# A change to a kernel

A Trainium2 kernel in raw Bass. Each change is traced through the code before it is run; then its result is given, and at the end why.

## The inputs

From the reference program:

~~~python
D_MODEL = 1024
BATCH = 1
SEQ = 256
DEPTH = 2
GRID_W = 64
CTX_LEN = 256
N_MIXERS = 3
N_MOD = 9
FFN_HIDDEN = 256 * ((8 * D_MODEL + 767) // 768)
FFN_RESIDUAL = 0.5
DN_HEAD_DIM = 128
DN_HEADS = D_MODEL // DN_HEAD_DIM
DN_CONV = 5
DN_CHUNK = 64
SWA_HEAD_DIM = 64
SWA_HEADS = D_MODEL // SWA_HEAD_DIM
SWA_KV_HEADS = SWA_HEADS // 4
WINDOW = 128
ATTN_BLOCK = 128
RET_HEADS = 4
RET_QK_DIM = D_MODEL // RET_HEADS
RET_V_DIM = 2 * RET_QK_DIM
RET_CHUNK = 128
ROPE_BASE = 10000.0
EPS = 1e-6
DEPTH_2 = 1
MEM_LEN = 256
NEG_INF = -1e30
CONV_DIM = D_MODEL
CONV_KERNEL = 31
SSD_INNER = 2 * D_MODEL
SSD_HEAD_DIM = 64
SSD_HEADS = SSD_INNER // SSD_HEAD_DIM
SSD_GROUPS = 4
SSD_STATE = 128
SSD_CONV = 4
SSD_CHUNK = 128
SSD_XBC = SSD_INNER + 2 * SSD_GROUPS * SSD_STATE
ATTN_HEADS = 16
ATTN_KV_HEADS = 4
ATTN_HEAD_DIM = 64
ATTN_DIM = ATTN_HEADS * ATTN_HEAD_DIM
ATTN_KV_DIM = ATTN_KV_HEADS * ATTN_HEAD_DIM
ATTN_WINDOW = 128
REL_BUCKETS = 32
REL_MAX_DIST = 128
XATTN_HEADS = 4
def setup_inputs(seed=0):
    out = dict(first_inputs(seed))
    for name, value in second_inputs(seed + 1).items():
        if name != "x":
            out[name + "_2"] = value
    return out
def setup_inputs(seed=0):
    import zlib
    import numpy as np
    out = dict(_drawn_inputs(seed))
    spreads = {}
    factors = {'norm_g': 5.744,
     'dn_o_gain': 8.0,
     'swa_q_gain': 8.0,
     'swa_k_gain': 8.0,
     'swa_sink': 8.0,
     'rel_table_2': 28.777,
     'norm_mix_2': 4.604,
     'gate_bias_2': 31.88,
     'conv_dw_b_2': 31.827,
     'conv_ln_g_2': 39.525,
     'conv_ln_b_2': 184.73,
     'ssd_conv_b_2': 32.759,
     'ssd_D_2': 200.0,
     'ssd_norm_g_2': 30.564,
     'attn_q_norm_2': 8.0,
     'attn_k_norm_2': 8.0,
     'attn_sinks_2': 200.0,
     'norm_xattn_2': 8.0,
     'norm_mem_2': 8.0,
     'xattn_q_norm_2': 8.0,
     'xattn_k_norm_2': 8.0,
     'norm_mlp_2': 14.176}
    for name, (base, spread) in spreads.items():
        noise = np.random.default_rng([zlib.crc32(name.encode()), seed]).standard_normal(out[name].shape)
        drawn = base * np.exp(spread * noise) if base else spread * noise
        out[name] = __import__('jax').numpy.asarray(drawn.astype(out[name].dtype))
    for name, factor in factors.items():
        out[name] = (out[name] * factor).astype(out[name].dtype)
    return out
~~~

## The kernel

This version passes the check below. Parts that the changes do not touch are left out, as marked.

~~~python
from contextlib import ExitStack
import concourse.bass as bass
from concourse import mybir
F32 = mybir.dt.float32
F32R = mybir.dt.float32r
ACT = mybir.ActivationFunctionType
ALU = mybir.AluOpType
AX_X = mybir.AxisListType.X
P = 128
D = 1024
KT = D // P
CTX, LAT = 256, 256
TOK = CTX + LAT
# ... lines 14 to 21 left out
CHUNKS = TOK // P
BLK, SMALL = 32, 5
# ... lines 24 to 30 left out
    def mark(self, *names):
        self.count += 1
        for name in names:
            assert self.steps.setdefault(name, self.count) == self.count, f"two steps are called {name}"
        return self.sem, 1
    def after(self, *name):
        if name not in self.steps:
            assert not self.counted, f"nothing makes {name}"
            return self.sem, 1
        return self.sem, self.steps[name]
# ... lines 41 to 75 left out
        self.PE, self.AC, self.DV, self.PO = (
            Progress(sem(name), steps.setdefault(name, {}), counted)
            for name in ("pe_done", "act_done", "dve_done", "pool_done"))
# ... lines 79 to 88 left out
        self.B = [ctx.enter_context(nc.psum_tensor(f"bank{b}", [P, BANK], F32)) for b in range(4)]
        self.upper = ctx.enter_context(nc.psum_tensor("upper_banks", [P, 4 * BANK], F32))
        self.B += [self.upper[:, b * BANK:(b + 1) * BANK] for b in range(4)]
        self.C = {}
# ... lines 93 to 101 left out
        self.mod, self.scale, self.gate = f("mod", 288), f("scale", 2, 3, 16), f("gate", 2, 3, 16)
        self.rms, self.rr = f("rms", 96), f("rr", 96)
# ... lines 104 to 112 left out
        at = self.at
# ... lines 114 to 119 left out
        self.sil, self.sq = f("silus", 120, 2, TOK), f("squares", 120, 2, TOK)
# ... lines 121 to 140 left out
        self.vnew, self.vnd, self.S = ([f(f"dn_{n}{d}", 120 + m + .5 * d, P) for d in range(2)] for m, n in enumerate(("vnew", "vnd", "state")))
        self.osq, self.ostat = f("dn_osq", 124, TOK), f("dn_ostat", 123, 32)
        self.rope, self.window = f("rope", 124, 2, LAT), f("window", 126, 2, TOK)
# ... lines 144 to 146 left out
        self.rt1, self.cols1 = f("swa_turned", 88, 2, TOK), f("swa_cols", 115, 2, 8, 4)
# ... lines 148 to 162 left out
        self.cme, self.st = f("ssd_cme", 10, 3, 2, P), f("ssd_st", 15, 2, P)
# ... lines 164 to 167 left out
        self.xsq = f("cross_squares", 116, 2, LAT)
        self.mem, self.mem_hi, self.mem_lo = f("mem", 64, KT, LAT), r("mem_hi", 72, KT, LAT), r("mem_lo", 48, KT, LAT)
        self.xk, self.xv, self.xq = f("cross_k", 88, KT, LAT), f("cross_v", 96, 2, D), f("cross_q", 24, KT, LAT)
        self.xo_hi, self.xo_lo = r("cross_o_hi", 32, KT, LAT), r("cross_o_lo", 40, KT, LAT)
        self.xsc, self.xpt, self.xcols = f("cross_scores", 108, 4, 256), f("cross_pt", 112, 2, 256), f("cross_cols", 114, 4, 8)
        self.mh_hi, self.mh_lo = r("hidden2_hi", 24, 4 * KT, LAT), r("hidden2_lo", 56, 4 * KT, LAT)
        self.relu, self.square = f("relus", 88, 4, LAT), f("relu_squares", 92, 4, LAT)
# ... lines 175 to 198 left out
    u, at = k.F.base[stream] + tile // per, tile % per * width
# ... lines 200 to 202 left out
def linear(k, pe, st, stream, n_tiles, depth, x, tokens, freed, ready=None, first=1, beside=None, banks=4):
# ... lines 204 to 207 left out
        mm = three(nc, k.B[n % banks][:, 0:tokens], w, x(d), d == 0, d == depth - 1)
# ... lines 209 to 236 left out
def linear_halves(k, pe, st, stream, n_tiles, depth, x, freed, norm, beside=None):
# ... lines 238 to 241 left out
        mm = three(nc, k.B[n][:, half_tokens(c)], w, [a[:, half_tokens(c)] for a in x(d)], d == 0 and c == 0, d == depth - 1)
# ... lines 243 to 297 left out
        src = k.sqs if n is None else k.sq[:, n % 2]
        for at in (2 * c, 2 * c + 1):
# ... lines 300 to 306 left out
    for at in (2 * c, 2 * c + 1):
        mm = k.nc.tensor.transpose(ck(k.B[5], at), k.rr[:, at:at + 1].to_broadcast([P, P]), k.C["ident"])
    mm.then_inc(*k.PE.mark((norm, "spread", c)))
def out_halves_pe(k, pe, st, stream, depth, x, freed, ready, norm, first=1):
    late = LATE[norm]
    linear(k, pe, st, stream, late[0], depth, x, TOK, freed, ready, first=first)
# ... lines 313 to 322 left out
    for at, (n, c, d) in enumerate(back):
# ... lines 324 to 333 left out
    mm = three(k.nc, late_bank(k, norm, n, c), w, [a[:, half_tokens(c)] for a in x(d)], d == 0 and n == LATE[norm][0], d == depth - 1)
# ... lines 335 to 341 left out
def late_act(k, act, norm, stream, parts):
    late, base = LATE[norm], k.F.base[stream]
    rms = lambda c: slice(2 * c, 2 * c + 2)
    def square(n, c):
        act.wait_ge(*k.DV.after(norm, "ev", n, c))
        if c == 0:
            act.wait_ge(*k.DV.after(norm, "sum", n - 2))
        k.nc.scalar.activation(k.sq[:, n % 2, half_tokens(c)], k.X[:, n, half_tokens(c)], ACT.Square).then_inc(*k.AC.mark((norm, "sq", n, c)))
# ... lines 350 to 353 left out
    def high(d, c):
        act.wait_ge(*k.DV.after(norm, "scaled", d, c))
        k.nc.scalar.activation(k.n_hi[:, d, half_tokens(c)], scaled_at(k, d), ACT.Identity,
                               bias=parts[c][3](d)).then_inc(*k.AC.mark((norm, "hi", d, c)))
# ... lines 358 to 380 left out
def late_dve(k, dve, st, norm, gate, parts):
# ... lines 382 to 387 left out
    def inverse(c):
        dve.wait_ge(*k.AC.after(norm, "rms", c))
        r = slice(2 * c, 2 * c + 2)
        nc.vector.reciprocal(k.rr[:, r], k.rms[:, r]).then_inc(*k.DV.mark((norm, "r", c)))
# ... lines 392 to 437 left out
        mm = nc.tensor.matmul(k.B[7][:, 8 * m:8 * m + 8], k.pieces[:, m * P:(m + 1) * P], k.C["sel"], start=True, stop=True)
# ... lines 439 to 451 left out
    at = slice(4 * u - 12, 4 * u + 4)
# ... lines 453 to 480 left out
    first = a if p == 0 else min(rows_until(st, p - 2) + ROW_LANDS - 1 if p >= 2 else a + ROW_LANDS - 1, b)
# ... lines 482 to 508 left out
def stat_pe(k, pe, st, d, tokens, bank=4):
    pe.wait_ge(*k.AC.after(st, "sq", d))
    for c in range(tokens // P):
        mm = k.nc.tensor.matmul(ck(k.B[bank], c), k.sq[:, d % 2, c * P:(c + 1) * P], k.C["ones"],
                                start=d == 0 and c == 0, stop=d == KT - 1, skip_group_check=True)
    mm.then_inc(*k.PE.mark((st, "stat", d)))
def busy_pe(k, n, bank=6):
    for _ in range(n):
        k.nc.tensor.matmul(k.B[bank][:, 0:256], k.C["ident"], k.C["cond_pack"][:, 0:256], start=True, stop=True)
def sums_pe(k, pe, st, tokens):
    for last, src in ((0, k.sqs), (1, k.sq[:, (KT - 1) % 2])):
# ... lines 520 to 523 left out
        if not last and st not in QUIET:
            busy_pe(k, 1)
    mm.then_inc(*k.PE.mark((st, "stat", KT - 1)))
def sums_act(k, act, st, d, src, ready):
# ... lines 528 to 531 left out
    to = k.sq[:, d % 2, 0:tokens] if d else k.sqs[:, 0:tokens]
# ... lines 533 to 539 left out
def rms_act(k, act, st, tokens, bank=4):
# ... lines 541 to 545 left out
def spread_pe(k, pe, st, tokens, bank=5):
    if st not in QUIET:
# ... lines 548 to 550 left out
        mm = k.nc.tensor.transpose(k.B[bank][:, c * P:(c + 1) * P], k.rr[:, c:c + 1].to_broadcast([P, P]), k.C["ident"])
    mm.then_inc(*k.PE.mark((st, "spread")))
    if st not in QUIET:
        busy_pe(k, BUSY[tokens])
BUSY = {TOK: 7, LAT: 4}
def norm_act(k, act, st, work, hi, parts):
    for d in range(KT):
        for n, (a, b, scale, shift) in enumerate(parts):
            act.wait_ge(*k.DV.after(st, "scaled", d, n))
            k.nc.scalar.activation(hi(d)[:, a:b], work(d)[:, a:b], ACT.Identity,
                                   bias=shift(d) if shift else 0.0).then_inc(*k.AC.mark((st, "hi", d, n)))
# ... lines 562 to 565 left out
def norm_scaled_dve(k, dve, st, d, src, work, parts, bank=5):
    if d == 0:
        dve.wait_ge(*k.PE.after(st, "spread"))
    for n, (a, b, scale, shift) in enumerate(parts):
# ... lines 570 to 572 left out
    for n, (a, b, scale, shift) in enumerate(parts):
# ... lines 574 to 581 left out
        if d and st in MODULATED:
# ... lines 583 to 587 left out
    if st in MODULATED:
# ... lines 589 to 593 left out
def modulated(k, l, n, first=0):
# ... lines 595 to 633 left out
        if st in ROWS:
# ... lines 635 to 645 left out
def out_pe(k, pe, st, stream, depth, x, tokens, freed, ready, stat=None, first=1, beside=None, late=False):
    def after(n):
        if beside is not None:
            beside(n)
    linear(k, pe, st, stream, KT, depth, x, tokens, freed, ready, first=first, beside=after)
    if stat and not late:
        sums_pe(k, pe, stat, tokens)
def out_act(k, act, st, stream, depth, tokens, stat=None, first=1):
# ... lines 654 to 657 left out
def out_dve(k, dve, st, tokens, gate=None, stat=None):
    nc = k.nc
    first = TOK - tokens
# ... lines 661 to 667 left out
            nc.vector.tensor_tensor(x, x, k.B[n % 4][:, 0:tokens], ALU.add).then_inc(*k.DV.mark((st, "ev", n)))
# ... lines 669 to 674 left out
    if stat in LATE:
# ... lines 676 to 686 left out
    nc, st = k.nc, "dn"
# ... lines 688 to 704 left out
                mm = nc.tensor.transpose(k.B[5][:, c * 32:(c + 1) * 32], k.abt[0:32, c * P:(c + 1) * P], k.C["ident"][0:32, 0:32])
# ... lines 706 to 724 left out
    nc, st = k.nc, "dn"
    B, dg, tmp = k.B, k.dg, k.ab_tmp
# ... lines 727 to 783 left out
    nc, st = k.nc, "dn"
    B, dg, tmp, C = k.B, k.dg, k.ab_tmp, k.C
# ... lines 786 to 823 left out
        mm = k.nc.tensor.matmul(ck(bank, c), lhs[:, c, :], rhs[:, c, :], start=True, stop=True)
# ... lines 825 to 834 left out
        for rows, to in which:
# ... lines 836 to 840 left out
        mm = k.nc.tensor.matmul(bank[to, c * 64:c * 64 + 64], lhs(c), rhs(c), start=True, stop=True)
# ... lines 842 to 844 left out
        mm = k.nc.tensor.transpose(ck(bank, c), src(c), k.C["ident"])
# ... lines 846 to 862 left out
    for bank, rhs, name, d in ((k.B[6], kh, "kk", 0), (k.B[7], qh, "kq", 1)):
# ... lines 864 to 908 left out
        mm = nc.tensor.matmul(ck(k.B[2 + d], c), k.Y[d][:, c, :], k.vtok[i % 2][:, c, :], start=c == 0, stop=True,
                              skip_group_check=True)
# ... lines 911 to 983 left out
def heads_pool(k, pool):
    nc = k.nc
    ident = k.level[:, 2 * SMALL, :].unsqueeze(1).to_broadcast([P, CHUNKS, BLK])
# ... lines 987 to 1027 left out
def heads_act(k, act):
# ... lines 1029 to 1045 left out
    def ys(i, d):
# ... lines 1047 to 1050 left out
        for c in range(CHUNKS):
            nc.scalar.activation(k.ps[d][:, c, :], k.Y[d][:, c, :], ACT.Identity,
                                 scale=column(dg["eg_neg"], (d * 4 + c) * 8 + i)).then_inc(*k.AC.mark(*([("head", i, "ys", d)] if c == 3 else [])))
# ... lines 1054 to 1072 left out
    for i in range(DN_HEADS + 1):
        levels, after = i < DN_HEADS, i + 1 < DN_HEADS
        for s in range(1, LAST + 1):
# ... lines 1076 to 1093 left out
            if t is not None and t < CHUNKS - 1:
                for d in range(2):
# ... lines 1096 to 1101 left out
                    nc.scalar.activation(k.vnd[d][:], k.vnew[d][:], ACT.Identity,
                                         scale=column(dg["ekd"], (d * 4 + c) * 8 + i - 1)).then_inc(*k.AC.mark(("head", i - 1, "vnd", t, d)))
# ... lines 1104 to 1259 left out
HEAD = 64
# ... lines 1261 to 1269 left out
def small_stat_pe(k, pe, st, name, n, chunks, sel, bank, at):
    if name == "q":
        pe.wait_ge(*(k.AC.after(st, "q rms", n - 1) if n else k.AC.after(st, "k rms", 1)))
    pe.wait_ge(*k.AC.after(st, name + " sq", n))
    for c in range(chunks):
        mm = k.nc.tensor.matmul(k.B[bank][:, at + 2 * c:at + 2 * c + 2], k.sq[:, n % 2, c * P:(c + 1) * P], sel,
                                start=True, stop=True)
    mm.then_inc(*k.PE.mark((st, name + " stat", n)))
def small_spread_pe(k, pe, st, name, n, chunks, bank, col, to):
# ... lines 1279 to 1283 left out
    mm.then_inc(*k.PE.mark((st, name + " spread", n)))
def window_project_pe(k, pe, w, norm, before):
    nc, st, x = k.nc, w.st, w.x
    kt, qt = w.n_tokens // P, LAT // P
    sel = k.C["sel64"]
    def key_norm(n):
        small_stat_pe(k, pe, st, "k", n, kt, sel, 4, 8 * n)
    def key_spread(n):
        if n:
            pe.wait_ge(*k.DV.after(st, "k normed", n - 1))
# ... lines 1294 to 1329 left out
    def turn(n):
        pe.wait_ge(*k.DV.after(st, "k normed", n))
        if n:
# ... lines 1333 to 1343 stand in the diff
        if w.rope and 1 <= n < 3:
            if n == 1:
# ... lines 1346 to 1356 stand in the diff
    def q_spread(n):
        if n == 0:
            pe.wait_ge(*k.DV.after(st, "k normed", 1))
        if n:
            pe.wait_ge(*k.DV.after(st, "q normed", n - 1))
# ... lines 1362 to 1374 stand in the diff
    def square(name, n, tile):
        tokens = tile.shape[-1]
        if name == "k" or n >= 2:
            if name == "q" or n >= 2:
# ... lines 1379 to 1385 stand in the diff
        scale, eps = (1.0 / HEAD, "eps") if name == "k" else (1.0, "eps_width")
        nc.scalar.activation(k.rms[:, at:at + width], k.B[4][:, at:at + width], ACT.Sqrt, scale=scale,
                             bias=k.C[eps]).then_inc(*k.AC.mark((st, name + " rms", n)))
    feed_act(k, act, k.F.ahead(w.streams[0], 2 * KT))
    for n in range(2):
        act.wait_ge(*k.PE.after(st + " k", "acc", n))
        nc.scalar.activation(w.keys[:, n, :], k.B[n][:, 0:w.n_tokens], ACT.Copy).then_inc(*k.AC.mark((st, "k", n)))
        square("k", n, w.keys[:, n, :])
# ... lines 1394 to 1396 left out
    for c in range(kt):
        act.wait_ge(*k.PE.after(st, "v"))
        nc.scalar.activation(w.v[:, c, :], k.B[w.vbank + c // 2][:, c % 2 * 256:c % 2 * 256 + 256], ACT.Copy).then_inc(*k.AC.mark((st, "v", c)))
# ... lines 1400 to 1407 stand in the diff
            band_act(k, act)
    root("q", KT - 1, 16 + 4 * (KT - 1), 2 * qt)
def window_project_dve(k, dve, w, fill=lambda n: None):
    nc, st, C = k.nc, w.st, k.C
    kt, qt = w.n_tokens // P, LAT // P
    def inverse(name, n, at, width):
        dve.wait_ge(*k.AC.after(st, name + " rms", n))
        nc.vector.reciprocal(k.rr[:, at:at + width], k.rms[:, at:at + width]).then_inc(*k.DV.mark((st, name + " r", n)))
# ... lines 1416 to 1429 stand in the diff
        dve.wait_ge(k.rope_landed, 32)
    for n in range(KT + 3):
# ... lines 1432 to 1445 stand in the diff
    return a, b, (b - a) // P
def half(t, hh):
    return t[hh * HEAD:(hh + 1) * HEAD]
def blk(b):
    return slice(b * P, (b + 1) * P)
def window_heads_pe(k, pe, w):
    nc, st = k.nc, w.st
    q_done = "q roped" if w.rope else "q normed"
    def scores(n, b):
# ... lines 1455 to 1459 left out
        for hh in range(2):
            x = 2 * b + hh
            if n:
                pe.wait_ge(*k.DV.after(st, "max", n - 1, x))
            nc.tensor.matmul(k.B[x][:, 0:e - a], half(w.q, hh)[:, n, blk(b)], half(w.keys, hh)[:, n // 4, a:e], start=True,
                             stop=True).then_inc(*k.PE.mark((st, "score", n, x)))
    def turned(n, x):
# ... lines 1467 to 1470 left out
        for t in range(kt):
            mm = nc.tensor.transpose(k.B[4 + x % 2][:, blk(t)], w.sc[:, n % 2, x, blk(t)], k.C["ident"])
        mm.then_inc(*k.PE.mark((st, "pT", n, x)))
# ... lines 1474 to 1479 stand in the diff
            pe.wait_ge(*k.DV.after("conv", CONV_APART))
        for hh in range(2):
            pe.wait_ge(*k.AC.after(st, "pt", n, 2 * b + hh))
        for t in range(kt):
            for hh in range(2):
                at = (2 * (n // 4) + hh) * HEAD
                mm = nc.tensor.matmul(half(k.B[6 + n % 2], hh)[:, blk(b)], w.v[:, a // P + t, at:at + HEAD], w.pt[:, 2 * b + hh, blk(t)],
# ... lines 1487 to 1493 stand in the diff
        turned(n, 1)
        scores(n + 1, 1)
# ... lines 1496 to 1500 left out
def window_heads_act(k, act, w):
    nc, st = k.nc, w.st
    nm, sums, es, tot, rt, sk = ([w.cols[:, p, m, :] for p in range(2)] for m in range(6))
    def exp(n, x):
# ... lines 1505 to 1508 left out
        s = w.sc[:, n % 2, x, 0:b - a]
        nc.scalar.activation(s, s, ACT.Exp, scale=-1.0, bias=nm[n % 2][:, x:x + 1],
                             accum_out=sums[n % 2][:, x:x + 1]).then_inc(*k.AC.mark((st, "exp", n, x)))
    def sink(n):
# ... lines 1513 to 1515 left out
        nc.scalar.activation(es[n % 2], sk[n % 2], ACT.Exp).then_inc(*k.AC.mark((st, "es", n)))
    def copy_p(n, x):
# ... lines 1518 to 1523 left out
        nc.scalar.activation(w.pt[:, x, 0:b - a], k.B[4 + x % 2][:, 0:b - a], ACT.Copy).then_inc(*k.AC.mark((st, "pt", n, x)))
    def out_high(n):
# ... lines 1526 to 1528 left out
        nc.scalar.activation(w.o_hi[:, n, :], k.B[6 + n % 2][:, 0:LAT], ACT.Copy).then_inc(*k.AC.mark((st, "o hi", n)))
# ... lines 1530 to 1543 left out
def window_heads_dve(k, dve, w, mask):
    nc, st = k.nc, w.st
    nm, sums, es, tot, rt, sk = ([w.cols[:, p, m, :] for p in range(2)] for m in range(6))
    def maximum(n, x):
        if n >= KT:
            return
        hh, b = COMBOS[x]
        a, e, kt = keys_of(w, x)
# ... lines 1552 to 1558 stand in the diff
        a, e, kt = keys_of(w, x)
        s = w.sc[:, n % 2, x, 0:e - a]
        nc.vector.tensor_scalar(s, s, rt[n % 2][:, x:x + 1], None, ALU.mult).then_inc(*k.DV.mark((st, "p", n, x)))
# ... lines 1562 to 1564 left out
        dve.wait_ge(*k.AC.after(st, "o hi", n))
        nc.vector.tensor_tensor(w.o_lo[:, n, :], k.B[6 + n % 2][:, 0:LAT], w.o_hi[:, n, :].bitcast(F32), ALU.subtract).then_inc(*k.DV.mark((st, "o lo", n)))
# ... lines 1567 to 1572 stand in the diff
        maximum(n, 3)
        dve.wait_ge(*k.DV.after(st, "max", n, 3))
        nc.vector.tensor_tensor(sk[p].rearrange("p (b h) -> p b h", b=2), nm[p].rearrange("p (b h) -> p b h", b=2),
                                w.sink[:, 2 * n:2 * n + 2].unsqueeze(1).to_broadcast([P, 2, 2]), ALU.subtract).then_inc(*k.DV.mark((st, "sk", n)))
# ... lines 1577 to 1579 left out
        nc.vector.tensor_tensor(tot[p], sums[p], es[p], ALU.add).then_inc(*k.DV.mark((st, "tot", n)))
        dve.wait_ge(*k.DV.after(st, "tot", n))
        nc.vector.reciprocal(rt[p], tot[p]).then_inc(*k.DV.mark((st, "rt", n)))
# ... lines 1583 to 1606 left out
def long_conv(k, dve):
    nc, w = k.nc, k.C["conv_dw_w"]
    for at in range(KT):
# ... lines 1610 to 1614 left out
        nc.vector.tensor_scalar(y, x, w[:, at, CONV - 1:CONV], k.C["conv_dw_b"][:, at:at + 1], ALU.mult,
                                ALU.add).then_inc(*k.DV.mark(("conv", at, CONV - 1)))
        yield
        for j in reversed(range(CONV - 1)):
            a = CONV - 1 - j
            dve.wait_ge(*k.DV.after("conv", at, j + 1))
            nc.vector.scalar_tensor_tensor(y[:, a:LAT], x[:, 0:LAT - a], w[:, at, j:j + 1], y[:, a:LAT], ALU.mult,
                                           ALU.add).then_inc(*k.DV.mark(("conv", at, j)))
# ... lines 1623 to 1648 left out
def gates_act(k, act):
    for n in range(24):
        feed_act(k, act, k.F.ahead("w_gate", (n + 1) * KT))
        act.wait_ge(*k.PE.after("gates", "acc", n))
        k.nc.scalar.activation(k.gates[:, n, :], k.B[n % 4][:, 0:LAT], ACT.Sigmoid,
                               bias=k.C["gate_bias"][:, n:n + 1]).then_inc(*k.AC.mark(("gates", "ev", n)))
# ... lines 1655 to 1689 left out
def beside_dve(k, dve, j):
    bank = k.B[2][:, 0:LAT]
# ... lines 1692 to 1742 left out
def xbc_act(k, act):
# ... lines 1744 to 1747 left out
    for n in range(24):
# ... lines 1749 to 1766 left out
        if 13 <= n < 17:
            for d in (2 * n - 26, 2 * n - 25):
                act.wait_ge(*k.DV.after("ln", "normed", d))
                nc.scalar.activation(k.cv[:, d, :], k.cv[:, d, :], ACT.Silu, scale=k.C["conv_ln_g"][:, d:d + 1],
                                     bias=k.C["conv_ln_b"][:, d:d + 1]).then_inc(*k.AC.mark(("ln", "silu", d)))
# ... lines 1772 to 1897 left out
def ssd_heads_act(k, act):
    nc, sg = k.nc, k.sg
    def first(j):
# ... lines 1901 to 1905 left out
        for x, (hh, c) in enumerate(SSD_COMBOS):
            col = c * 32 + 2 * j + hh
            at = c * P + hh * 64
            nc.scalar.activation(k.xdt[:, j % 3, c, hh, :], k.B[3 + j % 2][:, at:at + 64], ACT.Identity,
                                 scale=sg["dt"][:, col:col + 1]).then_inc(*k.AC.mark(*([("ssd", "xdt", j)] if x == 3 else [])))
# ... lines 1911 to 1919 left out
    def square(j):
        act.wait_ge(*k.PO.after("ssd", "y2", j))
        if j >= 2:
            act.wait_ge(*k.PE.after("ssd", "stat", j - 2))
        nc.scalar.activation(k.sq[:, j % 2, 0:LAT], k.z2[:, j, :], ACT.Square).then_inc(*k.AC.mark(("ssd", "sq", j)))
# ... lines 1925 to 2077 left out
def mix_pe(k, pe):
    out_pe(k, pe, "mix", "w_mix", KT, both2(k), LAT, lambda n: k.DV.after("mix", "ev", n - 4) if n >= 4 else k.AC.after("cross k", "ev", 4 + n),
           lambda d: k.PO.after("merged", "lo", d), stat="norm xattn", first=4, late=True,
           beside=lambda n: cross_stat_pe(k, pe, "cross k", KT - 6 + n) if n in (4, 5) else None)
def cross_vq_pe(k, pe):
# ... lines 2083 to 2097 left out
            if names:
                mm.then_inc(*k.PE.mark(*names))
# ... lines 2100 to 2154 stand in the diff
        act.wait_ge(*k.PE.after("cross v", e))
        for c in range(2):
# ... lines 2157 to 2180 stand in the diff
            mm = nc.tensor.matmul(k.B[x % 4][:, 0:256], k.xq[:, 2 * h + e, blk(b)], k.xk[:, 2 * h + e, :], start=e == 0, stop=e == 1)
        mm.then_inc(*k.PE.mark(("cross", "score", x)))
    def turned(x):
# ... lines 2184 to 2186 left out
        for t in range(2):
            mm = nc.tensor.transpose(k.B[4 + x % 2][:, blk(t)], k.xsc[:, x % 4, blk(t)], k.C["ident"])
        mm.then_inc(*k.PE.mark(("cross", "pT", x)))
    def output(x):
        h, b = CROSS[x]
# ... lines 2192 to 2194 left out
        for e in range(2):
            for t in range(2):
# ... lines 2197 to 2204 stand in the diff
        if x:
            output(x - 1)
        if x + 4 < 8:
            score(x + 4)
def cross_heads_act(k, act):
    nc = k.nc
    mx, nm, sums, rt = (k.xcols[:, n, :] for n in range(4))
    for x in range(10):
        if x < 8:
# ... lines 2214 to 2220 stand in the diff
            act.wait_ge(*k.PE.after("cross", "pT", y))
            if y >= 2:
                act.wait_ge(*k.PE.after("cross", "o", y - 2))
            nc.scalar.activation(k.xpt[:, y % 2, :], k.B[4 + y % 2][:, 0:256], ACT.Copy).then_inc(*k.AC.mark(("cross", "pt", y)))
        if x >= 2:
            y = x - 2
            h, b = CROSS[y]
            act.wait_ge(*k.PE.after("cross", "o", y))
            nc.scalar.activation(k.xo_hi[:, 2 * h:2 * h + 2, blk(b)], k.B[6 + y % 2][:, 0:256].rearrange("p (e t) -> p e t", e=2),
                                 ACT.Copy).then_inc(*k.AC.mark(("cross", "o hi", y)))
def cross_heads_dve(k, dve):
# ... lines 2232 to 2241 stand in the diff
        nc.vector.tensor_tensor(k.xo_lo[:, 2 * h:2 * h + 2, blk(b)], k.B[6 + y % 2][:, 0:256].rearrange("p (e t) -> p e t", e=2),
                                k.xo_hi[:, 2 * h:2 * h + 2, blk(b)].bitcast(F32), ALU.subtract).then_inc(*k.DV.mark(("cross", "o lo", y)))
    for x in range(2):
        maximum(x)
    for x in range(10):
        if x < 8:
            dve.wait_ge(*k.AC.after("cross", "exp", x))
            nc.vector.reciprocal(rt[:, x:x + 1], sums[:, x:x + 1]).then_inc(*k.DV.mark(("cross", "rt", x)))
            dve.wait_ge(*k.DV.after("cross", "rt", x))
            nc.vector.tensor_scalar(k.xsc[:, x % 4, :], k.xsc[:, x % 4, :], rt[:, x:x + 1], None, ALU.mult).then_inc(*k.DV.mark(("cross", "p", x)))
# ... lines 2252 to 2255 left out
def mlp2_pe(k, pe):
    freed = lambda n: k.DV.after("up2", "square", n - 8) if n >= 8 else None
    linear(k, pe, "up2", "w_mlp_up", 4 * KT, KT, both2(k), LAT, freed, norm_ready(k, "norm mlp"), first=4, banks=8)
    out_pe(k, pe, "down2", "w_mlp_down", 4 * KT, lambda d: (k.mh_hi[:, d, :], k.mh_lo[:, d, :]), LAT,
           lambda n: k.DV.after("down2", "ev", n - 4) if n >= 4 else k.DV.after("up2", "square", 4 * KT - 8 + n),
           lambda d: k.DV.after("up2", "lo", max(d, 4 * KT - 5)) if d == 0 or d > 4 * KT - 5 else None)
def mlp2_act(k, act):
    nc = k.nc
    def high(n):
        act.wait_ge(*k.DV.after("up2", "square", n))
        nc.scalar.activation(k.mh_hi[:, n, :], k.square[:, n % 4, :], ACT.Copy).then_inc(*k.AC.mark(("up2", "hi", n)))
    for n in range(4 * KT):
        feed_act(k, act, k.F.ahead("w_mlp_up", max(n + 1, 4) * KT))
        act.wait_ge(*k.PE.after("up2", "acc", n))
        if n >= 4:
            act.wait_ge(*k.DV.after("up2", "square", n - 4))
# ... lines 2272 to 2276 left out
def mlp2_dve(k, dve):
    nc = k.nc
    def low(n):
        dve.wait_ge(*k.AC.after("up2", "hi", n))
        nc.vector.tensor_tensor(k.mh_lo[:, n, :], k.square[:, n % 4, :], k.mh_hi[:, n, :].bitcast(F32), ALU.subtract).then_inc(*k.DV.mark(("up2", "lo", n)))
    for n in range(4 * KT):
# ... lines 2283 to 2285 left out
        nc.vector.tensor_tensor(k.square[:, n % 4, :], k.relu[:, n % 4, :], k.B[n % 8][:, 0:LAT], ALU.mult).then_inc(*k.DV.mark(("up2", "square", n)))
# ... lines 2287 to 2353 left out
def start_dve(k, dve):
    src, work, hi, lo = first_norm(k, TOK)
# ... lines 2356 to 2406 left out
def norm_of_act(k, act, st, tokens, where, parts):
    src, work, hi, lo = where
# ... lines 2409 to 2447 left out
def norm_of_dve(k, dve, st, tokens, where, parts):
    src, work, hi, lo = where
    norm_dve(k, dve, st, src, work, hi, lo, tokens, parts)
def dve_program(k, dve):
# ... lines 2452 to 2479 left out
    xbc_dve(k, dve)
    ssd_heads_dve(k, dve)
# ... lines 2482 to 2489 stand in the diff
    mlp2_dve(k, dve)
def pool_program(k, pool):
    norm = lambda st, where: norm_pool(k, pool, st, *where[1:])
# ... lines 2493 to 2522 left out
def sp_program(k, sp, out):
# ... lines 2524 to 2531 left out
    def rope():
        sp.wait_ge(*k.DV.after("ada mod", ROWS["mlp10"][1] // KT - 1))
        sp.dma_start(k.rope[:], dram["late_rope"]).then_inc(k.rope_landed, 16)
        sp.dma_start(k.window[:], dram["late_window"]).then_inc(k.rope_landed, 16)
# ... lines 2536 to 2608 left out
def shape_constants(c, t):
# ... lines 2610 to 2620 left out
    c["ident"] = np.eye(P, dtype=f)
    c["ones"] = np.ones((P, P), f)
    c["eps"] = np.full((P, 1), EPS, f)
    c["sel"] = (np.arange(P)[:, None] // 32 * 2 + np.arange(P)[:, None] % 32 - np.where(np.arange(P)[:, None] % 32 < 2, 0, 99) == np.arange(8)[None, :]).astype(f)
    c["sel64"] = (np.arange(P)[:, None] // HEAD == np.arange(2)[None, :]).astype(f)
    c["until"] = np.stack([a.astype(f) for a in ahead], 1)
    c["behind"] = np.stack([np.where(a, f(0), f(-1e30)) for a in ahead], 1)
    c["eps_width"] = np.full((P, 1), EPS * HEAD, f)
    c["eps_xattn"] = np.full((P, 1), EPS * 256, f)
    t["late_level"] = np.tile(np.stack([a.astype(f) for a in level], 1), (P // BLK, 1, 1))
    rot = np.zeros((P, P), f)
    for m in range(P):
        rot[(m + 32, m) if m % HEAD < 32 else (m - 32, m)] = -1 if m % HEAD < 32 else 1
    c["rot"] = rot
    n = np.arange(LAT)
    inv = (f(10000.0) ** (-np.arange(16, dtype=f) / f(16))).astype(f)
# ... lines 2637 to 2643 stand in the diff
    bucket = np.where(dist < 16, np.maximum(dist, 0), np.minimum(large, 31))
    band = np.where((dist >= 0) & (dist < 128), f(0), f(-1e30))
# ... lines 2646 to 2721 left out
~~~

## The check

Each version is built for the chip and then run in the instruction-level simulator with its race detector on. The run must end, and the outputs must be finite and agree with the reference within bounds. A version can fail by a data race, a semaphore race, a deadlock, NaN or inf, wrong values, a read of memory that it has not written, or a refusal by the build. The simulator fills memory that was never written with NaN and refuses most reads of bytes that still belong to an earlier tile.

## Change 1, to the kernel above

~~~diff
--- before.py
+++ after.py
@@ -1333,11 +1333,6 @@
             pe.wait_ge(*k.DV.after(st, "k roped", n - 1))
         nc.tensor.matmul(k.B[7][:, 0:LAT], k.C["rot"], w.keys[:, n, w.first:w.first + LAT], start=True,
                          stop=True).then_inc(*k.PE.mark((st, "k rot", n)))
-    def q_turn(n):
-        pe.wait_ge(*k.DV.after(st, "q normed", n))
-        if n:
-            pe.wait_ge(*k.DV.after(st, "q roped", n - 1))
-        nc.tensor.matmul(k.B[6][:, 0:LAT], k.C["rot"], w.q[:, n, :], start=True, stop=True).then_inc(*k.PE.mark((st, "q rot", n)))
     def beside(n):
         if n < 2:
             key_spread(n)
@@ -1346,11 +1341,11 @@
                 pe.wait_ge(*k.AC.after(st, "v", kt - 1))
             turn(n - 1)
         if n >= 1:
-            small_stat_pe(k, pe, st, "q", n - 1, qt, sel, 4, 16 + 4 * (n - 1))
-        if n >= 2:
+            query_stat_pe(k, pe, w, n - 1)
+        if n >= 2 and not w.rope:
             q_spread(n - 2)
-        if w.rope and n >= 3:
-            q_turn(n - 3)
+        if n >= 1 and w.rope:
+            query_turn_pe(k, pe, w, n - 1)
         if w.rope and n == 5:
             pe.wait_ge(*k.DV.after(st, "k roped", 1))
             band_pe(k, pe)
@@ -1362,13 +1357,20 @@
         small_spread_pe(k, pe, st, "q", n, qt, 5, 16 + 4 * n, 0)
     linear(k, pe, st + " q", w.streams[2], KT, KT, lambda d: [t[:, d, w.first:w.first + LAT] for t in x], LAT,
            lambda n: k.AC.after(st + " q", "ev", n - 4) if n >= 4 else k.AC.after(st, "k", n) if n < 2 else before(n), beside=beside)
-    small_stat_pe(k, pe, st, "q", KT - 1, qt, sel, 4, 16 + 4 * (KT - 1))
-    for n in range(KT - 2, KT):
-        q_spread(n)
-        if w.rope:
-            q_turn(n - 1)
-    if w.rope:
-        q_turn(KT - 1)
+    if not w.rope:
+        query_stat_pe(k, pe, w, KT - 1)
+        for n in range(KT - 2, KT):
+            q_spread(n)
+def query_stat_pe(k, pe, w, n):
+    small_stat_pe(k, pe, w.st, "q", n, LAT // P, k.C["sel64"], 4, query_inverse(n))
+def query_turn_pe(k, pe, w, n):
+    st = w.st
+    pe.wait_ge(*k.AC.after(st + " q", "ev", n))
+    if n:
+        pe.wait_ge(*k.DV.after(st, "q roped", n - 1))
+    k.nc.tensor.matmul(k.B[6][:, 0:LAT], k.C["rot"], w.q[:, n, :], start=True, stop=True).then_inc(*k.PE.mark((st, "q rot", n)))
+def query_inverse(n, x=0):
+    return 16 + 4 * n + x
 def window_project_act(k, act, w):
     nc, st = k.nc, w.st
     kt, qt = w.n_tokens // P, LAT // P
@@ -1379,7 +1381,8 @@
                 act.wait_ge(*k.PE.after(st, name + " stat", n - 2))
         else:
             act.wait_ge(*k.PE.after(st, "k stat", n))
-        act.wait_ge(*k.AC.after(*((st, "k", n) if name == "k" else (st + " q", "ev", n))))
+        if name == "k" or not w.rope:
+            act.wait_ge(*k.AC.after(*((st, "k", n) if name == "k" else (st + " q", "ev", n))))
         nc.scalar.activation(k.sq[:, n % 2, 0:tokens], tile, ACT.Square).then_inc(*k.AC.mark((st, name + " sq", n)))
     def root(name, n, at, width):
         act.wait_ge(*k.PE.after(st, name + " stat", 1 if name == "k" else n))
@@ -1400,8 +1403,14 @@
     for n in range(KT):
         feed_act(k, act, k.F.ahead(w.streams[2], (n + 1) * KT))
         act.wait_ge(*k.PE.after(st + " q", "acc", n))
-        nc.scalar.activation(w.q[:, n, :], k.B[n % 4][:, 0:LAT], ACT.Copy).then_inc(*k.AC.mark((st + " q", "ev", n)))
-        square("q", n, w.q[:, n, :])
+        if w.rope:
+            square("q", n, k.B[n % 4][:, 0:LAT])
+            if n == 0:
+                act.wait_ge(*k.DV.after(st, "gain"))
+            nc.scalar.activation(w.q[:, n, :], k.B[n % 4][:, 0:LAT], ACT.Identity, scale=w.gains[:, 0:1]).then_inc(*k.AC.mark((st + " q", "ev", n)))
+        else:
+            nc.scalar.activation(w.q[:, n, :], k.B[n % 4][:, 0:LAT], ACT.Copy).then_inc(*k.AC.mark((st + " q", "ev", n)))
+            square("q", n, w.q[:, n, :])
         if n:
             root("q", n - 1, 16 + 4 * (n - 1), 2 * qt)
         if w.rope and n == 6:
@@ -1416,14 +1425,9 @@
     def scaled(name, n, tile, gain):
         dve.wait_ge(*k.PE.after(st, name + " spread", n))
         nc.vector.scalar_tensor_tensor(tile, tile, gain, k.B[5][:, 0:tile.shape[-1]], ALU.mult, ALU.mult).then_inc(*k.DV.mark((st, name + " normed", n)))
-    def roped(name, n, tile, bank):
-        dve.wait_ge(*k.PE.after(st, name + " rot", n))
-        t = k.rt1[:, n % 2, 0:LAT]
-        nc.vector.tensor_tensor(t, k.B[bank][:, 0:LAT], k.rope[:, 1, :], ALU.mult).then_inc(*k.DV.mark((st, name + " sin", n)))
-        nc.vector.tensor_tensor(tile, tile, k.rope[:, 0, :], ALU.mult).then_inc(*k.DV.mark((st, name + " cos", n)))
-        dve.wait_ge(*k.DV.after(st, name + " cos", n))
-        nc.vector.tensor_tensor(tile, tile, t, ALU.add).then_inc(*k.DV.mark((st, name + " roped", n)))
     nc.vector.tensor_scalar(w.sink, w.sink, -1.0, None, ALU.mult).then_inc(*k.DV.mark((st, "sink")))
+    if w.rope:
+        nc.vector.tensor_scalar(w.gains[:, 0:1], w.gains[:, 0:1], -1.0, None, ALU.mult).then_inc(*k.DV.mark((st, "gain")))
     for n in range(2):
         inverse("k", n, 8 * n, 2 * kt)
     if w.rope:
@@ -1432,14 +1436,28 @@
         if n < 2:
             scaled("k", n, w.keys[:, n, :], w.gains[:, 1:2])
         if w.rope and 1 <= n < 3:
-            roped("k", n - 1, w.keys[:, n - 1, w.first:w.first + LAT], 7)
-        if 1 <= n <= KT:
-            inverse("q", n - 1, 16 + 4 * (n - 1), 2 * qt)
-        if 2 <= n < KT + 2:
+            roped_dve(k, dve, st, "k", n - 1, w.keys[:, n - 1, w.first:w.first + LAT], 7)
+        if w.rope and 1 <= n < KT:
+            roped_dve(k, dve, st, "q", n - 1, w.q[:, n - 1, :], 6)
+        if 1 <= n <= (KT - 1 if w.rope else KT):
+            inverse("q", n - 1, query_inverse(n - 1), 2 * qt)
+        if 2 <= n < KT + 2 and not w.rope:
             scaled("q", n - 2, w.q[:, n - 2, :], w.gains[:, 0:1])
-        if w.rope and n >= 3:
-            roped("q", n - 3, w.q[:, n - 3, :], 6)
         fill(n)
+def roped_dve(k, dve, st, name, n, tile, bank):
+    nc = k.nc
+    dve.wait_ge(*k.PE.after(st, name + " rot", n))
+    t = k.rt1[:, n % 2, 0:LAT] if name == "q" else k.rt1[:, n % 2, LAT:2 * LAT]
+    nc.vector.tensor_tensor(t, k.B[bank][:, 0:LAT], k.rope[:, 1, :], ALU.mult).then_inc(*k.DV.mark((st, name + " sin", n)))
+    nc.vector.tensor_tensor(tile, tile, k.rope[:, 0, :], ALU.mult).then_inc(*k.DV.mark((st, name + " cos", n)))
+    dve.wait_ge(*k.DV.after(st, name + " cos", n))
+    nc.vector.tensor_tensor(tile, tile, t, ALU.add).then_inc(*k.DV.mark((st, name + " roped", n)))
+def last_query_dve(k, dve, w):
+    n, st = KT - 1, w.st
+    roped_dve(k, dve, st, "q", n, w.q[:, n, :], 6)
+    at = query_inverse(n)
+    dve.wait_ge(*k.AC.after(st, "q rms", n))
+    k.nc.vector.reciprocal(k.rr[:, at:at + 4], k.rms[:, at:at + 4]).then_inc(*k.DV.mark((st, "q r", n)))
 COMBOS = [(hh, b) for b in range(2) for hh in range(2)]
 def keys_of(w, x):
     a, b = w.blocks[COMBOS[x][1]]
@@ -1474,6 +1492,8 @@
     def outputs(n, b):
         a, e = w.blocks[b]
         kt = (e - a) // P
+        if n == 0 and b == 0 and w.rope:
+            pe.wait_ge(*k.DV.after(st, "q roped", KT - 1))
         if n >= 2 and b == 0:
             pe.wait_ge(*k.DV.after(st, "o lo", n - 2))
         if n == 1 and b == 0 and not w.rope:
@@ -1487,7 +1507,11 @@
                                       start=t == 0, stop=t == kt - 1)
         mm.then_inc(*k.PE.mark((st, "o", n, b)))
     scores(0, 0)
+    if w.rope:
+        query_stat_pe(k, pe, w, KT - 1)
     scores(0, 1)
+    if w.rope:
+        query_turn_pe(k, pe, w, KT - 1)
     scores(1, 0)
     for n in range(KT):
         turned(n, 0)
@@ -1552,7 +1576,12 @@
         dve.wait_ge(*k.PE.after(st, "score", n, x))
         if n >= 2:
             dve.wait_ge(*k.PE.after(st, "pT", n - 2, x))
-        nc.vector.tensor_tensor_reduce(w.sc[:, n % 2, x, 0:e - a], k.B[x][:, 0:e - a], mask(n, hh, b), -1.0,
+        scale = -1.0
+        if w.rope:
+            if x == 0:
+                dve.wait_ge(*k.DV.after(st, "q r", n))
+            scale = k.rr[:, query_inverse(n, x):query_inverse(n, x) + 1]
+        nc.vector.tensor_tensor_reduce(w.sc[:, n % 2, x, 0:e - a], k.B[x][:, 0:e - a], mask(n, hh, b), scale,
                                        w.sink[:, 2 * n + hh:2 * n + hh + 1], ALU.add, ALU.min,
                                        nm[n % 2][:, x:x + 1]).then_inc(*k.DV.mark((st, "max", n, x)))
     def share(n, x):
@@ -1567,6 +1596,8 @@
     dve.wait_ge(*k.DV.after(st, "sink"))
     maximum(0, 0)
     maximum(0, 1)
+    if w.rope:
+        last_query_dve(k, dve, w)
     for n in range(KT):
         p = n % 2
         maximum(n, 2)
@@ -2100,55 +2131,57 @@
     linear(k, pe, "cross q", "w_xq", KT, KT, both2(k), LAT,
            lambda n: k.AC.after("cross q", "ev", n - 4) if n >= 4 else k.AC.after("cross v", n // 2, n % 2), norm_ready(k, "norm xattn"),
            first=1, beside=lambda n: cross_beside_pe(k, pe, n))
-    cross_stat_pe(k, pe, "cross q", KT - 1)
-    cross_spread_pe(k, pe, "cross q")
 def cross_beside_pe(k, pe, n):
     if n:
         cross_stat_pe(k, pe, "cross q", n - 1)
     if n == 1:
-        cross_spread_pe(k, pe, "cross k")
+        cross_spread_pe(k, pe)
 def cross_stat_pe(k, pe, st, n):
     at = (0 if st == "cross k" else 8) + n // 2 * 2
     pe.wait_ge(*k.AC.after(st, "sq", n))
     if st == "cross q" and n == 0:
         pe.wait_ge(*k.AC.after("cross k", "rms"))
+    if st == "cross q" and n and n % 2 == 0:
+        pe.wait_ge(*k.AC.after("cross q", "rms", n // 2 - 1))
     for c in range(2):
         mm = k.nc.tensor.matmul(k.B[7][:, at + c:at + c + 1], k.xsq[:, n % 2, blk(c)], k.C["ones"][:, 0:1],
                                 start=n == 0 and c == 0, stop=n % 2 == 1, skip_group_check=True)
     mm.then_inc(*k.PE.mark((st, "stat", n)))
-def cross_spread_pe(k, pe, st):
-    at = 0 if st == "cross k" else 8
-    pe.wait_ge(*k.DV.after(st, "r"))
-    if st == "cross q":
-        pe.wait_ge(*k.DV.after("cross k", "normed", KT - 1))
+def cross_spread_pe(k, pe):
+    pe.wait_ge(*k.DV.after("cross k", "r"))
     for h in range(4):
         for c in range(2):
             mm = k.nc.tensor.transpose(k.B[5 + h // 2][:, (h % 2) * 256 + c * P:(h % 2) * 256 + (c + 1) * P],
-                                       k.rr[:, 16 + at + 2 * h + c:17 + at + 2 * h + c].to_broadcast([P, P]), k.C["ident"])
-    mm.then_inc(*k.PE.mark((st, "spread")))
-def cross_evict_act(k, act, st, n, to):
-    act.wait_ge(*k.PE.after(st, "acc", n))
-    k.nc.scalar.activation(to[:, n, :], k.B[n % 4][:, 0:LAT], ACT.Copy).then_inc(*k.AC.mark((st, "ev", n)))
-    act.wait_ge(*k.AC.after(st, "ev", n))
+                                       k.rr[:, 16 + 2 * h + c:17 + 2 * h + c].to_broadcast([P, P]), k.C["ident"])
+    mm.then_inc(*k.PE.mark(("cross k", "spread")))
+def cross_square_act(k, act, st, n, src):
     if n >= 2 or st == "cross q":
         act.wait_ge(*k.PE.after(*((st, "stat", n - 2) if n >= 2 else ("cross k", "stat", KT - 2 + n))))
-    k.nc.scalar.activation(k.xsq[:, n % 2, :], to[:, n, :], ACT.Square).then_inc(*k.AC.mark((st, "sq", n)))
-def cross_root_act(k, act, st):
-    at = 0 if st == "cross k" else 8
-    act.wait_ge(*k.PE.after(st, "stat", KT - 1))
-    scale, eps = (1.0 / 256, "eps") if st == "cross k" else (1.0, "eps_xattn")
-    k.nc.scalar.activation(k.rms[:, 16 + at:24 + at], k.B[7][:, at:at + 8], ACT.Sqrt, scale=scale, bias=k.C[eps]).then_inc(*k.AC.mark((st, "rms")))
+    k.nc.scalar.activation(k.xsq[:, n % 2, :], src, ACT.Square).then_inc(*k.AC.mark((st, "sq", n)))
+def cross_root_act(k, act):
+    act.wait_ge(*k.PE.after("cross k", "stat", KT - 1))
+    k.nc.scalar.activation(k.rms[:, 16:24], k.B[7][:, 0:8], ACT.Sqrt, scale=1.0 / 256, bias=k.C["eps"]).then_inc(*k.AC.mark(("cross k", "rms")))
+def cross_q_root_act(k, act, h):
+    at = cross_inverse(h, 0)
+    act.wait_ge(*k.PE.after("cross q", "stat", 2 * h + 1))
+    k.nc.scalar.activation(k.rms[:, at:at + 2], k.B[7][:, at - 16:at - 14], ACT.Sqrt,
+                           bias=k.C["eps_xattn"]).then_inc(*k.AC.mark(("cross q", "rms", h)))
+def cross_inverse(h, b):
+    return 24 + 2 * h + b
 def cross_k_act(k, act):
     for n in range(KT):
         feed_act(k, act, k.F.ahead("w_xk", (n + 1) * KT) - (1 if n == KT - 1 else 0))
-        cross_evict_act(k, act, "cross k", n, k.xk)
+        act.wait_ge(*k.PE.after("cross k", "acc", n))
+        k.nc.scalar.activation(k.xk[:, n, :], k.B[n % 4][:, 0:LAT], ACT.Copy).then_inc(*k.AC.mark(("cross k", "ev", n)))
+        act.wait_ge(*k.AC.after("cross k", "ev", n))
+        cross_square_act(k, act, "cross k", n, k.xk[:, n, :])
 def cross_vq_act(k, act):
     nc = k.nc
     feed_act(k, act, k.F.base["w_xv"] + SLOTS + 1)
     rms_act(k, act, "norm xattn", LAT)
     feed_act(k, act, k.F.base["w_xv"] + SLOTS + 3)
     norm_act(k, act, "norm xattn", lambda d: k.work2[:, d, :], lambda d: k.m_hi[:, d, :], gains_of(k, "norm_xattn"))
-    cross_root_act(k, act, "cross k")
+    cross_root_act(k, act)
     feed_act(k, act, k.F.ahead("w_xv", KT * 4))
     for e in range(2):
         feed_act(k, act, k.F.base["w_xv"] + 4 * (e + 1) + SLOTS)
@@ -2157,24 +2190,31 @@
             nc.scalar.activation(k.xv[:, c, e * 512:(e + 1) * 512], k.B[2 * e + c][:], ACT.Copy).then_inc(*k.AC.mark(("cross v", e, c)))
     for n in range(KT):
         feed_act(k, act, k.F.ahead("w_xq", (n + 1) * KT))
-        cross_evict_act(k, act, "cross q", n, k.xq)
-    cross_root_act(k, act, "cross q")
-def cross_normed_dve(k, dve, st, tile, gain):
-    at = 0 if st == "cross k" else 8
-    dve.wait_ge(*k.AC.after(st, "rms"))
-    k.nc.vector.reciprocal(k.rr[:, 16 + at:24 + at], k.rms[:, 16 + at:24 + at]).then_inc(*k.DV.mark((st, "r")))
-    dve.wait_ge(*k.PE.after(st, "spread"))
+        if n % 2 and n > 1:
+            cross_q_root_act(k, act, n // 2 - 1)
+        act.wait_ge(*k.PE.after("cross q", "acc", n))
+        cross_square_act(k, act, "cross q", n, k.B[n % 4][:, 0:LAT])
+        nc.scalar.activation(k.xq[:, n, :], k.B[n % 4][:, 0:LAT], ACT.Identity,
+                             scale=k.C["xattn_gains"][:, n % 2:n % 2 + 1]).then_inc(*k.AC.mark(("cross q", "ev", n)))
+    cross_q_root_act(k, act, 3)
+def cross_normed_dve(k, dve):
+    dve.wait_ge(*k.AC.after("cross k", "rms"))
+    k.nc.vector.reciprocal(k.rr[:, 16:24], k.rms[:, 16:24]).then_inc(*k.DV.mark(("cross k", "r")))
+    dve.wait_ge(*k.PE.after("cross k", "spread"))
     for n in range(KT):
         h = n // 2
-        k.nc.vector.scalar_tensor_tensor(tile[:, n, :], tile[:, n, :], k.C["xattn_gains"][:, gain + n % 2:gain + n % 2 + 1],
+        k.nc.vector.scalar_tensor_tensor(k.xk[:, n, :], k.xk[:, n, :], k.C["xattn_gains"][:, 2 + n % 2:3 + n % 2],
                                          k.B[5 + h // 2][:, (h % 2) * 256:(h % 2) * 256 + 256], ALU.mult,
-                                         ALU.mult).then_inc(*k.DV.mark((st, "normed", n)))
+                                         ALU.mult).then_inc(*k.DV.mark(("cross k", "normed", n)))
 CROSS = [(h, b) for h in range(4) for b in range(2)]
 def cross_heads_pe(k, pe):
     nc = k.nc
     def score(x):
         h, b = CROSS[x]
-        pe.wait_ge(*k.DV.after("cross q", "normed", 2 * h + 1))
+        if b == 0:
+            pe.wait_ge(*k.DV.after("cross k", "normed", 2 * h + 1))
+        if x < 4:
+            pe.wait_ge(*k.AC.after("cross q", "ev", 4 + x))
         if x >= 4:
             pe.wait_ge(*k.AC.after("cross", "exp", x - 4))
         for e in range(2):
@@ -2197,8 +2237,11 @@
                 at = (2 * h + e) * P
                 mm = nc.tensor.matmul(k.B[6 + x % 2][:, blk(e)], k.xv[:, t, at:at + P], k.xpt[:, x % 2, blk(t)], start=t == 0, stop=t == 1)
         mm.then_inc(*k.PE.mark(("cross", "o", x)))
-    for x in range(4):
-        score(x)
+    score(0)
+    score(1)
+    cross_stat_pe(k, pe, "cross q", KT - 1)
+    score(2)
+    score(3)
     for x in range(9):
         if x < 8:
             turned(x)
@@ -2214,7 +2257,8 @@
             act.wait_ge(*k.DV.after("cross", "nm", x))
             if x >= 4:
                 act.wait_ge(*k.PE.after("cross", "pT", x - 4))
-            nc.scalar.activation(k.xsc[:, x % 4, :], k.B[x % 4][:, 0:256], ACT.Exp, bias=nm[:, x:x + 1],
+            nc.scalar.activation(k.xsc[:, x % 4, :], k.B[x % 4][:, 0:256], ACT.Exp,
+                                 scale=k.rr[:, cross_inverse(*CROSS[x]):cross_inverse(*CROSS[x]) + 1], bias=nm[:, x:x + 1],
                                  accum_out=sums[:, x:x + 1]).then_inc(*k.AC.mark(("cross", "exp", x)))
         if 1 <= x < 9:
             y = x - 1
@@ -2232,10 +2276,16 @@
     nc = k.nc
     mx, nm, sums, rt = (k.xcols[:, n, :] for n in range(4))
     def maximum(x):
+        if x == 0:
+            for h in range(4):
+                at = cross_inverse(h, 0)
+                dve.wait_ge(*k.AC.after("cross q", "rms", h))
+                nc.vector.reciprocal(k.rr[:, at:at + 2], k.rms[:, at:at + 2]).then_inc(*k.DV.mark(("cross q", "r", h)))
         dve.wait_ge(*k.PE.after("cross", "score", x))
         nc.vector.reduce_max(mx[:, x:x + 1], k.B[x % 4][:, 0:256], AX_X).then_inc(*k.DV.mark(("cross", "max", x)))
         dve.wait_ge(*k.DV.after("cross", "max", x))
-        nc.vector.tensor_scalar(nm[:, x:x + 1], mx[:, x:x + 1], -1.0, None, ALU.mult).then_inc(*k.DV.mark(("cross", "nm", x)))
+        at = cross_inverse(*CROSS[x])
+        nc.vector.tensor_scalar(nm[:, x:x + 1], mx[:, x:x + 1], k.rr[:, at:at + 1], -1.0, ALU.mult, ALU.mult).then_inc(*k.DV.mark(("cross", "nm", x)))
     def outs(y):
         h, b = CROSS[y]
         dve.wait_ge(*k.AC.after("cross", "o hi", y))
@@ -2482,8 +2532,7 @@
     ssd_out_dve(k, dve)
     out_dve(k, dve, "mix", LAT, stat="norm xattn")
     norm_of_dve(k, dve, "norm xattn", LAT, second_norm(k), gains_of(k, "norm_xattn"))
-    cross_normed_dve(k, dve, "cross k", k.xk, 2)
-    cross_normed_dve(k, dve, "cross q", k.xq, 0)
+    cross_normed_dve(k, dve)
     cross_heads_dve(k, dve)
     out_dve(k, dve, "cross out", LAT, stat="norm mlp")
     norm_of_dve(k, dve, "norm mlp", LAT, second_norm(k), gains_of(k, "norm_mlp"))
@@ -2637,7 +2686,7 @@
     ang = np.concatenate([(n // 64).astype(f)[:, None] * inv, (n % 64).astype(f)[:, None] * inv], 1)
     t["late_rope"] = np.stack([np.tile(fn(ang).astype(f).T, (4, 1)) for fn in (np.cos, np.sin)], 1)
     q, key = np.arange(P)[:, None], np.arange(LAT)[None, :]
-    window = [np.where(np.abs(q + P * b - key) <= 128, f(0), f(-1e30)) for b in range(2)]
+    window = [np.where(np.abs(q + P * b - key) <= 128, f(0), f(1e30)) for b in range(2)]
     t["late_window"] = np.stack([np.concatenate([np.zeros((P, CTX), f), m], 1) for m in window], 1)
     dist = 255 - np.arange(384)
     large = 16 + (np.log(np.maximum(dist, 1).astype(f) / f(16)) / f(np.log(128 / 16)) * f(16)).astype(np.int32)
~~~

### Trace

1. The hunks, in order.
- `q_turn` is removed. `beside` calls `query_stat_pe(n-1)` (B4 columns 16+4(n-1)) and, for rope, `query_turn_pe(n-1)` (B6); `q_spread` stays for non-rope only.
- The tail of `window_project_pe` keeps the last stat and spreads for non-rope only.
- `square` drops the "ev" wait for rope q. ScalarE squares from B[n%4], then writes `w.q` scaled by `w.gains[:,0:1]`.
- VectorE negates `w.gains[:,0:1]` (mark "gain"). `roped_dve` puts k in `rt1[..., LAT:2*LAT]`. `last_query_dve` is new.
- `outputs(0,0)` waits "q roped" 7. The last q stat and turn move between the first scores.
- `tensor_tensor_reduce` takes an `rr` column as scale.
- Cross: the q spread is removed, the q stat gains an "rms" wait, there are roots per head (B7 columns 8..15 into `rms` 24..31), `xq` is scaled by gains, `score` has new waits, Exp is scaled by `rr`, `maximum(0)` gains four reciprocals, and `nm` reads `rr`.
- The window mask becomes +1e30.

2. Window signs and index. `q` is negated, so B[x] holds -s. (-s + mask) times r gives -s·r, and masked entries give a large positive number, which the min ignores; `Exp(scale=-1.0, bias=nm)` sends them to 0. The stat column is `at + 2*c + head` and `COMBOS` gives x = 2b + hh, so `query_inverse(n, x)` picks block b, head hh. The q root uses scale 1.0 and `eps_width`, which folds in 1/8. The squares come from the bank before the gain, and the rotation is linear per token. The values are consistent.

3. Window ScalarE. `square("q", n, B[n%4])` follows the wait on `st+" q" "acc" n`. The bank is freed by "ev" n-4, which now comes after the square. For n=0 the wait on "gain" covers the gains read, and later n follow it on the same queue. `[P,1]` scale pointers on Identity are already legal in `ys`.

4. B4 in the window. `small_stat_pe` for q n waits "q rms" n-1 before it writes B4, so it never overlaps a root. Stat 7 now sits after `scores(0,0)`, and the final `root("q", 7)` reads B4 columns 44..47. `turned(0,0)` then writes B4. Does it follow the root? Its waits are left out. It transposes `w.sc` after "p" (0,0), which is issued after `last_query_dve`; that function waits "q rms" 7. The chain closes if the unseen wait is on "p".

5. B6 in the window. Turn n waits "ev" n and "q roped" n-1. Turn 0 at `beside(1)` follows the wait on "v" kt-1 in the same `beside`. Turn 7 is read by "q sin" 7, and `outputs(0,0)` writes B6 only after `pe.wait_ge(... "q roped", KT - 1)`. `rt1` is [2, TOK=512], so `LAT:2*LAT` = 256:512 is in bounds and is written by "k sin" before the add reads it.

6. Window liveness and `rr`. PE: scores(0,0), stat 7 (needs "q rms" 6 and "q sq" 7 from ScalarE, which need only stat 6 and acc 7), scores(0,1), turn 7 (needs "q roped" 6 from VectorE trip n=7), scores(1,0) (needs "max" 0,0 and 0,1, both issued before `last_query_dve`). No cycle appears. The read of `rr` in `maximum` has its own line: `dve.wait_ge(*k.DV.after(st, "q r", n))` at x == 0, and x = 1..3 come later on the same queue. For n=7 the mark comes from `last_query_dve`. That read-after-write is closed.

7. Cross B7. Stat n for even n > 0 waits "rms" n//2-1. Root h is issued before acc 2h+3 on ScalarE. `beside(n)` runs stat n-1: stat 2 at `beside(3)` needs root 0, which needs stat 1 from `beside(2)`. Could an odd stat overlap a root? Stat 3 follows stat 2, which waited root 0, and root 1 waits stat 3. Stat 7 follows stat 6, which waited root 2. Only stat 0, c=0 has `start`, so each head's columns overwrite on the first write and add on the second. Stat 0 still waits "cross k" "rms". `output(1)` writes B7 after "pt" 1, which ScalarE issues after root 3.

8. Cross scores. `score(x)` writes B[x%4], which held q tile 4+x; it waits "ev" 4+x, a count that also covers `xq` tiles up to 4+x. Score 3 waits "ev" 7, so heads 2 and 3 are covered. "normed" 2h+1 covers `xk`. `turned` writes B5, last read by "normed" 3, which score 2 waited on. B6 is read by "normed" 4..7; `output(0)` waits downstream of "p" 0, which VectorE issues later. Liveness: `maximum(0)` needs root 3, which needs stat 7, issued after score 1 with no VectorE dependence beyond "normed" 1.

9. Cross `rr` on VectorE. In `maximum(0)` four reciprocals write `rr[:, 24:26]`, `26:28`, `28:30`, `30:32`, marked ("cross q","r",h). The queue then runs: wait PE "score" 0, `reduce_max`, `dve.wait_ge(*k.DV.after("cross", "max", x))`, then `tensor_scalar(nm, mx, k.rr[:, at:at + 1], ...)` with at = 24. No line waits on "r" by name. Is the same-engine read-after-write open? The Trainium skill page "VectorE: DVE Perf Modes" states that a [P,1] result used as the next op's scalar is read stale without a semaphore. Here `mark` increments one counting semaphore per engine, and `after` returns the step's count. If the reciprocals take counts m+1..m+4, "max" 0 is m+5, and the wait needs the value m+5. That value is reached only when all four reciprocal increments have also fired, each on its own completion. The wait therefore covers the writes, for x=0 and every later x up to 7 (column 31).

10. Cross `rr` on ScalarE. Exp x reads `rr[:, 24+2h+b]` after `act.wait_ge(*k.DV.after("cross", "nm", x))`, whose count exceeds m+4. The next writer of `rr` is the "norm mlp" reciprocal, far downstream. The values hold because r > 0: max(s)·r equals max(s·r), the bias is -mx·r, and the partition is the query token of block b, matching stat chunk c. `eps_xattn` with default scale folds in 1/16.

11. Removed waits. "q normed" no longer exists for rope. `turn` uses "k normed", `scores` uses `q_done` = "q roped", and `q_spread` is skipped. Left-out lines that name removed steps cannot be seen. One other point concerns `tensor_tensor_reduce`: it now has a pointer scale beside the pointer `w.sink`. Both are fp32, which meets the shared-dtype rule of the Trainium skill page "DVE: scalar operands, raw-bit mode, write accounting and state across instructions". Whether the builder takes a pointer in that slot, the Trainium skill does not say.

12. Weighing. No printed line leaves a certain fault. The riskiest new access is the `rr` pointer read in the cross `nm`, which has no named wait and is closed by `dve.wait_ge(*k.DV.after("cross", "max", x))` through the count. Next come the B4 hand-over after root 7, which rests on an unseen wait, and a possible refusal of the pointer scale. The forecast is a pass, with a race as the likeliest alternative.

Verdict before the run: it passes the check (chance of passing: 66 in 100).

### Result

The version passed the check. It also gave the right result on a Trainium2 chip.

## Why change 1 passed

A near version failed with a data race:

~~~text
PsumBankConflict: PSUM bank conflict (core 0): Activation READ(upper_banks) and the earlier PE WRITE(upper_banks) both use PSUM bank 7, partitions 0-31, and nothing orders them: the earlier instruction is PE instruction #16261 and engine Activation is only synchronized with PE instructions through #16259.
Prior Instruction I-26681 :  PE Matmult out=[dt.float32@upper_banks_set+1547:[[2048, 128], [1, 1]]] in=[dt.float32@k_cond_pack_set+537:[[665, 128], [1, 1]], dt.float32@cross_squares_190_set+128:[[512, 128], [1, 128]]] start_tensor_calc=False stop_tensor_calc=False tile_size=(128, 128) tile_position=(0, 0)  update:S[pe_done]++1
[cut]
~~~

From that version to this one:

~~~diff
--- before.py
+++ after.py
@@ -2142,4 +2142,6 @@
     if st == "cross q" and n == 0:
         pe.wait_ge(*k.AC.after("cross k", "rms"))
+    if st == "cross q" and n and n % 2 == 0:
+        pe.wait_ge(*k.AC.after("cross q", "rms", n // 2 - 1))
     for c in range(2):
         mm = k.nc.tensor.matmul(k.B[7][:, at + c:at + c + 1], k.xsq[:, n % 2, blk(c)], k.C["ones"][:, 0:1],
@@ -2189,10 +2191,10 @@
     for n in range(KT):
         feed_act(k, act, k.F.ahead("w_xq", (n + 1) * KT))
+        if n % 2 and n > 1:
+            cross_q_root_act(k, act, n // 2 - 1)
         act.wait_ge(*k.PE.after("cross q", "acc", n))
         cross_square_act(k, act, "cross q", n, k.B[n % 4][:, 0:LAT])
         nc.scalar.activation(k.xq[:, n, :], k.B[n % 4][:, 0:LAT], ACT.Identity,
                              scale=k.C["xattn_gains"][:, n % 2:n % 2 + 1]).then_inc(*k.AC.mark(("cross q", "ev", n)))
-        if n % 2 and n > 1:
-            cross_q_root_act(k, act, n // 2 - 1)
     cross_q_root_act(k, act, 3)
 def cross_normed_dve(k, dve):
~~~

The weakest place is bank 7. `cross_stat_pe` writes the per-head sums there while `cross_q_root_act` reads a finished head. The Trainium skill page "PSUM — Partial Sum Buffer" gives the rule: two engines in one bank and quadrant collide even on different columns. The message agrees with it.

The near version's writer is `upper_banks_set+1547`. Since 1547 − 3·512 = 11, it is column `at + c` with `at` = 10 and c = 1. Its operand `cross_squares_190_set+128` is slot 0, block 1, so n is even. That makes it stat 2. The reader is cut off; it is likely root 0 on columns 8 and 9. Root 0 waited for "stat" 1, and stat 2 waited only for "sq" 2, which ScalarE issues before that root. Nothing ordered the two.

The line `pe.wait_ge(*k.AC.after("cross q", "rms", n // 2 - 1))` holds stats 2, 4 and 6 behind roots 0, 1 and 2. Stats 3, 5 and 7 are each issued after such a wait, and root h waits for stat 2h+1. Moving the root ahead of the "acc" wait brings it earlier. That move alone would leave stat 2 unordered with root 0 (not run). This version also ran correctly on a chip.

The trace in hindsight. Step 7 decided it: it found the "rms" wait and paired stats 2, 3, 6 and 7 with their roots. Step 12 ranked the `rr` read as the riskiest access and did not list bank 7, where the near version failed.

Several steps rested on left-out lines:
- Step 4 relied on the wait in `turned`.
- Steps 7 and 8 relied on the waits in `output`.
- Step 10 relied on the next writer of `rr`.

Step 2 inferred the operand order of `tensor_tensor_reduce`.

The result settles three doubts. The builder accepts the pointer scale, the detector found no race at the B4 hand-over or the `rr` read, and the values match on the chip.

To carry over. When one read of a PSUM bank after all matmuls is split into per-head reads between them, check that each later matmul into that bank waits for the read before it, even where the columns differ.
